# A change to a kernel

A Trainium2 kernel in raw Bass. Each change is traced through the code before it is run; then its result is given, and at the end why.

## The inputs

From the reference program:

~~~python
D_MODEL = 1024
BATCH = 1
SEQ = 256
DEPTH = 2
DEC_BATCH = 8
DEC_SEQ = 1
PAST_LEN = 2048
PAGE_SIZE = 128
N_META = 16
NH_M = 4
DH_M = 128
W_M = NH_M * DH_M
MLSTM_CHUNK = 128
C_CONV = 512
CONV_W = 31
H_A = 8
KV_A = 2
DH_A = 64
ROT_DIM = DH_A // 4
ROPE_THETA = 500000.0
WINDOW = 128
ATTN_BLOCK = WINDOW
D_FF = 2816
FFN_CONV_W = 3
IN_SIZES = (W_M, W_M, W_M, NH_M, NH_M, W_M, C_CONV, C_CONV, H_A * DH_A, KV_A * DH_A, KV_A * DH_A, 3 * D_MODEL)
IN_COLS = sum(IN_SIZES)
RMS_EPS = 1e-6
LN_EPS = 1e-5
kernel_name = "hybrid_mlstm_conformer_swa_step"
_drawn_inputs = setup_inputs
def setup_inputs(seed: int = 0) -> dict:
    key = jax.random.key(seed)
    ks = list(jax.random.split(key, 40))
    def nrm(shape, scale):
        return scale * jax.random.normal(ks.pop(), shape, jnp.float32)
    wb = min(WINDOW, PAST_LEN)
    d = {}
    d['x_prompt'] = nrm((BATCH, SEQ, D_MODEL), 1.0)
    d['x_sample'] = nrm((DEC_BATCH, DEC_SEQ, D_MODEL), 1.0)
    d['state_mlstm_c'] = nrm((DEPTH, DEC_BATCH, NH_M, DH_M, DH_M), 0.05)
    d['state_mlstm_n'] = nrm((DEPTH, DEC_BATCH, NH_M, DH_M), 0.1)
    d['state_mlstm_m'] = nrm((DEPTH, DEC_BATCH, NH_M), 1.0)
    d['state_conv'] = nrm((DEPTH, DEC_BATCH, CONV_W - 1, C_CONV), 0.5)
    d['cache_swa_k'] = nrm((DEPTH, DEC_BATCH, wb, KV_A, DH_A), 1.0)
    d['cache_swa_v'] = nrm((DEPTH, DEC_BATCH, wb, KV_A, DH_A), 1.0)
    d['state_ffn_conv'] = nrm((DEPTH, DEC_BATCH, FFN_CONV_W - 1, D_FF), 1.0)
    d['meta_tokens'] = nrm((N_META, D_MODEL), 1.0)
    d['norm1_g'] = 1.0 + nrm((DEPTH, D_MODEL), 0.02)
    d['w_in'] = nrm((DEPTH, D_MODEL, IN_COLS), D_MODEL ** -0.5)
    d['b_igate'] = nrm((DEPTH, NH_M), 0.1)
    d['b_fgate'] = 3.0 + nrm((DEPTH, NH_M), 0.5)
    d['w_mlstm_out'] = nrm((DEPTH, W_M, D_MODEL), W_M ** -0.5)
    d['w_dconv'] = nrm((DEPTH, CONV_W, C_CONV), CONV_W ** -0.5)
    d['b_dconv'] = nrm((DEPTH, C_CONV), 0.02)
    d['ln_conv_g'] = 1.0 + nrm((DEPTH, C_CONV), 0.02)
    d['ln_conv_b'] = nrm((DEPTH, C_CONV), 0.02)
    d['w_conv_out'] = nrm((DEPTH, C_CONV, D_MODEL), C_CONV ** -0.5)
    d['attn_sinks'] = nrm((DEPTH, H_A), 0.5)
    d['w_attn_out'] = nrm((DEPTH, H_A * DH_A, D_MODEL), (H_A * DH_A) ** -0.5)
    d['b_merge'] = nrm((DEPTH, 3 * D_MODEL), 0.02)
    d['w_out'] = nrm((DEPTH, D_MODEL, D_MODEL), D_MODEL ** -0.5)
    d['norm2_g'] = 1.0 + nrm((DEPTH, D_MODEL), 0.02)
    d['w_ffn_gate'] = nrm((DEPTH, D_MODEL, D_FF), D_MODEL ** -0.5)
    d['w_ffn_up'] = nrm((DEPTH, D_MODEL, D_FF), D_MODEL ** -0.5)
    d['w_ffn_conv'] = nrm((DEPTH, FFN_CONV_W, D_FF), FFN_CONV_W ** -0.5)
    d['b_ffn_conv'] = nrm((DEPTH, D_FF), 0.02)
    d['w_ffn_down'] = nrm((DEPTH, D_FF, D_MODEL), D_FF ** -0.5)
    d['final_norm_g'] = 1.0 + nrm((D_MODEL,), 0.02)
    return d
def setup_inputs(seed=0):
    import zlib
    import numpy as np
    out = dict(_drawn_inputs(seed))
    spreads = {}
    factors = {'attn_sinks': 5.553, 'b_merge': 3.838, 'final_norm_g': 2.797}
    for name, (base, spread) in spreads.items():
        noise = np.random.default_rng([zlib.crc32(name.encode()), seed]).standard_normal(out[name].shape)
        drawn = base * np.exp(spread * noise) if base else spread * noise
        out[name] = __import__('jax').numpy.asarray(drawn.astype(out[name].dtype))
    for name, factor in factors.items():
        out[name] = (out[name] * factor).astype(out[name].dtype)
    return out
~~~

## The kernel

This version passes the check below. Parts that the changes do not touch are left out, as marked.

~~~python
from contextlib import ExitStack
import numpy as np
import concourse.bass as bass
from concourse import mybir
F32 = mybir.dt.float32
F32R = mybir.dt.float32r
ALU = mybir.AluOpType
ACT = mybir.ActivationFunctionType
AX = mybir.AxisListType
P = 128
D_MODEL = 1024
SEQ = 256
# ... lines 13 to 18 left out
W_M = NH_M * DH_M
C_CONV = 512
CONV_W = 31
HIST = CONV_W - 1
H_A = 8
KV_A = 2
R_A = H_A // KV_A
DH_A = 64
ROT_DIM = DH_A // 4
ROPE_THETA = 500000.0
# ... lines 29 to 32 left out
LN_EPS = 1e-5
NP = N_META + SEQ
T = NP + NS
KD = D_MODEL // P
KC = C_CONV // P
# ... lines 38 to 69 left out
def constants():
# ... lines 71 to 78 left out
    inv = np.power(np.float32(ROPE_THETA), -np.arange(half, dtype=np.float32) / half).astype(np.float32)
    ang = (pos[None, :] * inv[:, None]).astype(np.float32).astype(np.float64)
# ... lines 81 to 104 left out
def weight_pieces():
    out = []
    def add(kind, i, nk, ncol, tiles, k0=0):
        out.append((kind, i, nk, ncol, tiles, k0))
    for kind, count in (("glub", 4), ("glua", 4), ("ka", 1), ("va", 1), ("qa", 4)):
        for i in range(count):
            add(kind, i, KD, P, [(kind, i)])
    add("if", 0, KD, 8, [("if", 0)])
# ... lines 113 to 119 stand in the diff
        add("out", i, KD, P, [("out", i)])
    for i in range(KF):
# ... lines 122 to 129 left out
PIECES = weight_pieces()
N_PIECES = len(PIECES)
SLOTS = 6
AHEAD = 4
assert N_PIECES % SLOTS == 0
# ... lines 135 to 141 stand in the diff
LAST_RUN = {(kind, t): r for r, (n, kind, t) in enumerate(RUNS)}
FIRST_RUN = {(kind, t): r for r, (n, kind, t) in reversed(list(enumerate(RUNS)))}
TILES = sorted(LAST_RUN, key=lambda k: LAST_RUN[k])
TILE_NO = {k: i for i, k in enumerate(TILES)}
ON_ACT = ("glub", "ka", "va", "qa", "km", "vm", "qm", "o", "g")
ACT_NO, DVE_NO = {}, {}
for _k in TILES:
    _d = ACT_NO if _k[0] in ON_ACT else DVE_NO
    _d[_k] = len(_d)
DMAS = [2 if k[0] in ("qa", "yc") or k[:2] == ("qm", 0) else 1 for k in PIECES]
RAW_THROUGH = []
for _n in range(N_PIECES):
# ... lines 154 to 156 left out
for _kind in ("out", "down"):
    for _t in range(KD):
        _n = RUNS[LAST_RUN[_kind, _t]][0] + (1 if _t < KD - 1 else 0)
# ... lines 160 to 165 stand in the diff
        return nk
# ... lines 167 to 171 left out
MASKS_THROUGH = [1, 2, 4, 6, 8, 10]
# ... lines 173 to 175 left out
def program(nc, ins, outs):
# ... lines 177 to 180 left out
    with ExitStack() as ctx:
# ... lines 182 to 196 left out
        zone = {}
# ... lines 198 to 200 left out
        def at(name, shape, offset_floats, dt=F32):
            size = int(np.prod(shape[1:]))
            assert offset_floats + size <= arena_floats, (name, offset_floats, size)
            zone[name] = (offset_floats, offset_floats + size)
            return nc.alloc_sbuf_tensor_at(name, shape, dt, offset=arena_at + 4 * offset_floats)
        TK = KC * T
        gates = at("gates", [P, 24, T], 0)
# ... lines 208 to 217 left out
        merged = at("merged", [P, KD, T], o)
        u_pad = at("u_pad", [P, KC, HIST + NP], o)
# ... lines 220 to 246 left out
        assert o <= zone["cache_k_rows"][0]
        prod = at("prod", [P, 2, T], zb)
        squares = at("squares", [P, 4, T], zb)
        vd = at("vd", [NS, NS, P], zone["cache_v_rows"][0])
        conv_rows = at("conv_rows", [HIST, C_CONV], zone["scores"][0])
        conv_rows_s = at("conv_rows_s", [NS, C_CONV], zone["scores"][0] + C_CONV)
        kv_rows = at("kv_rows", [P, 4 * P], zone["probs_t"][0])
        o = zone["va_rows"][0]
# ... lines 255 to 257 left out
        km_rows = at("km_rows", [P, 3, W_M], o); o += 3 * W_M
# ... lines 259 to 281 left out
        dw_b = at("dw_b", [P, NH_M, 2 * NS], o); o += 2 * NH_M * NS
# ... lines 283 to 288 stand in the diff
        p_keys = at("p_keys", [P, 64], o); o += 64
# ... lines 290 to 292 left out
        gate_buf = at("gate_buf", [P, 4, T], zone["o_sig"][0])
        last_gates = at("last_gates", [P, 10, KF], zone["ml_hi"][0])
        gate_rows = at("gate_rows", [110, 2, P], zone["ml_hi"][0] + 224)
# ... lines 296 to 301 left out
        ps_tile = [ctx.enter_context(nc.psum_tensor(f"ps_tile{i}", [P, 512], F32)) for i in range(3)]
        work = [ctx.enter_context(nc.psum_tensor(f"work{i}", [P, 512], F32)) for i in range(5)]
# ... lines 304 to 310 left out
        def sem(name, per_layer, before=0):
# ... lines 312 to 314 left out
        def value(name, l, k):
            per_layer, before = counts[name]
            return l * per_layer + before + k
# ... lines 318 to 320 left out
        raw_in = [sem(f"raw_in{i}", RAW_THROUGH[N_PIECES - SLOTS + i]) for i in range(SLOTS)]
# ... lines 322 to 334 left out
        runs_done = sem("runs_done", N_RUNS, 6)
# ... lines 336 to 349 left out
        ln_summed = sem("ln_summed", 2)
# ... lines 351 to 364 left out
        w_hi_ready = sem("w_hi_ready", N_PIECES)
# ... lines 366 to 381 left out
        ln_std = sem("ln_std", 1)
# ... lines 383 to 400 left out
        took_dve = sem("took_dve", len(DVE_NO), KD)
# ... lines 402 to 416 left out
        masked = sem("masked", MASKS_THROUGH[-1])
# ... lines 418 to 421 left out
        ln_inv = sem("ln_inv", 5)
# ... lines 423 to 436 left out
        w_split = [sem(f"w_split{i}", SPLIT_THROUGH[N_PIECES - SLOTS + i]) for i in range(SLOTS)]
# ... lines 438 to 478 left out
        def _(sp):
# ... lines 480 to 486 left out
            with nc.sync.Fori(0, DEPTH) as l:
# ... lines 488 to 525 left out
                def load_c(h):
                    if h == 0:
                        sp.wait_ge(att_lo_ready, value("att_lo_ready", l, 3))
                    if h >= 2:
                        sp.compute_val(value("nums_done", l, h - 1))
                        sp.wait_ge(c_stored[h % 2], value(f"c_stored{h % 2}", l, 16 * (h // 2)))
                        sp.wait_ge(nums_done, value("nums_done", l, h - 1))
                    sp.dma_start(c_head[h % 2][:, :, :], state_c[l, :, h].rearrange("b k v -> k b v")).then_inc(c_in[h % 2], 16)
                def store_c(h):
                    sp.wait_ge(c_new, value("c_new", l, 2 * h + 2))
                    sp.dma_start(s_c[l, :, h].rearrange("b k v -> k b v"), c_head[h % 2][:, :, :]).then_inc(c_stored[h % 2], 16)
# ... lines 537 to 551 left out
                def store_c_prompt():
                    sp.wait_ge(c_prompt_ready, value("c_prompt_ready", l, 4))
                    sp.dma_start(p_c[l, 0].rearrange("h k v -> k h v"), c_prompt[:, :, :]).then_inc(stored, 16)
                def store_n():
# ... lines 556 to 565 left out
                def stores_done():
                    sp.compute_val(value("kv_stored", l, 64))
                    sp.compute_val(value("stored", l, 16 * STORES))
                    sp.compute_val(value("runs_done", l, RUNS_THROUGH[N_PIECES - 2 - SLOTS]))
                    sp.wait_ge(conv_stored, value("conv_stored", l, 32))
                    sp.wait_ge(c_stored[0], value("c_stored0", l, 32))
                    sp.wait_ge(c_stored[1], value("c_stored1", l, 32))
# ... lines 573 to 581 stand in the diff
                        move()
                    used = RUNS_THROUGH[n - SLOTS] if n >= SLOTS else RUNS_THROUGH[n - SLOTS + N_PIECES] - N_RUNS
                    sp.wait_ge(runs_done, value("runs_done", l, used))
                    for dst, src in weight_source(l, n):
                        sp.dma_start(dst, src).then_inc(raw_in[n % SLOTS], 16)
# ... lines 587 to 592 left out
        def _(pe):
# ... lines 594 to 596 left out
            for c in range(KD):
                if c >= 4:
                    pe.wait_ge(took_dve, c - 3)
# ... lines 600 to 613 left out
            pe.wait_ge(took_dve, 5)
# ... lines 615 to 617 left out
            with nc.tensor.Fori(0, DEPTH) as l:
# ... lines 619 to 629 left out
                def project(pieces):
                    runs = []
                    for n in pieces:
# ... lines 633 to 636 left out
                        for j, tile in enumerate(tiles):
# ... lines 638 to 641 left out
                            if opens and t >= 3:
# ... lines 643 to 645 left out
                                else:
                                    pe.wait_ge(took_dve, value("took_dve", l, DVE_NO[old] + 1))
# ... lines 648 to 689 left out
                def turn_new_conv():
                    pe.wait_ge(took_dve, value("took_dve", l, DVE_NO["glua", KC - 1] + 1))
# ... lines 692 to 703 left out
                def rotate():
                    pe.wait_ge(hist_ready, value("hist_ready", l, 3))
                    pe.wait_ge(took_act, value("took_act", l, ACT_NO["qa", 3] + 1))
                    for i, bank in enumerate((0, 3, 4, 1, 2)):
                        if bank == 1:
                            pe.wait_ge(keys_ready, value("keys_ready", l, 2))
                        src = qa_t[:, i, :] if i < R_A else ka_t[:, :]
                        mm(work[bank][:, 0:T], con("rot"), src, start=True, stop=True).then_inc(rotated, 1)
                def move_f():
                    pe.wait_ge(took_dve, value("took_dve", l, DVE_NO["if", 0] + 1))
# ... lines 714 to 752 left out
                def score_unit(u):
# ... lines 754 to 763 left out
                def turn_probs(u):
# ... lines 765 to 778 left out
                def values_unit(u):
# ... lines 780 to 791 left out
                def turn_ml(i):
                    t0, n = BLOCKS[i]
                    bk, bv = ((0, 1), (2, 3), (0, 1))[i]
                    if i == 0:
                        pe.wait_ge(took_act, value("took_act", l, ACT_NO["vm", 3] + 1))
                        pe.wait_ge(masked, value("masked", l, MASKS_THROUGH[-1]))
# ... lines 798 to 807 left out
                def turn_a_wt():
                    pe.wait_ge(dw_ready, value("dw_ready", l, 2))
                    pe.wait_ge(att_lo_ready, value("att_lo_ready", l, 3))
                    for i, (t0, n) in enumerate(BLOCKS):
                        for c, row in ((8 * i, a_row), (8 * i + 4, wt_row)):
                            mm(work[4][0:n, c:c + 4], row[:, t0:t0 + n], ident[0:4, 0:4], start=True, stop=True)
                def spread_dw():
                    for h in range(NH_M):
                        m = mm(work[4][:, 32 + 16 * h:48 + 16 * h], con("sel", 4)[:, h * P:(h + 1) * P], cdw_row[:, NP:NP + 2 * NS],
                               start=True, stop=True)
                    m.then_inc(dw_spread, 1)
# ... lines 819 to 827 left out
                def outer(i):
                    h, half = divmod(i, 2)
                    pe.wait_ge(vd_ready, value("vd_ready", l, h + 1))
                    if i == 0:
                        pe.wait_ge(sk_rows_ready, value("sk_rows_ready", l, 2))
                    else:
                        pe.wait_ge(c_new, value("c_new", l, i))
                    mm(work[3][:, 0:512], dk_rows[:, h * P:(h + 1) * P],
                       vd[:, 4 * half:4 * half + 4, :].rearrange("p b v -> p (b v)"), start=True, stop=True).then_inc(outer_done, 1)
                def nums_sample(h):
                    pe.wait_ge(c_new, value("c_new", l, 2 * h + 2))
                    for b in range(NS):
                        m = mm(work[4][:, T + h * NS + b:T + h * NS + b + 1], c_head[h % 2][:, b, :], qm_t[:, h, NP + b:NP + b + 1],
                               start=True, stop=True)
                    m.then_inc(nums_done, 1)
                def score_ml(h):
# ... lines 844 to 852 left out
                def nums_prompt(h):
# ... lines 854 to 861 left out
                    k = [km_rows[0:ns, blk, h * P:(h + 1) * P] for blk, ns, _, _, _ in SOURCES]
# ... lines 863 to 875 left out
                def sum_conv():
# ... lines 877 to 881 left out
                    m.then_inc(ln_summed, 1)
                def sum_conv_squares():
# ... lines 884 to 886 left out
                    m.then_inc(ln_summed, 1)
# ... lines 888 to 894 left out
                def spread_inverse():
                    pe.wait_ge(dots_inv, value("dots_inv", l, 2))
                    pe.wait_ge(ln_std, value("ln_std", l, 1))
# ... lines 898 to 902 left out
                def turn_gates():
                    pe.wait_ge(last_gate_kept, value("last_gate_kept", l, KF))
                    for half in range(2):
                        m = turn(work[1][0:110, half * P:(half + 1) * P],
# ... lines 907 to 968 stand in the diff
            for i, (t0, n) in enumerate(Y_BLOCKS):
# ... lines 970 to 982 left out
            eng.wait_ge(runs_done, value("runs_done", l, LAST_RUN[tile] + 1))
        @block.scalar
        def _(act):
            go = nc.scalar.activation
            def root_mean(w_sum, n, eps, src, dst, signal):
                act.wait_ge(*w_sum)
                go(dst, src, ACT.Sqrt, bias=eps, scale=1.0 / n).then_inc(signal, 1)
            for c in range(KD):
                act.wait_ge(took_dve, c + 1)
# ... lines 992 to 994 left out
            with nc.scalar.Fori(0, DEPTH) as l:
# ... lines 996 to 999 left out
                def norm(k):
                    root_mean((squares_summed, value("squares_summed", l, KD * k)), D_MODEL, RMS_EPS, work[0][:, 0:T], rms[:, :], rms_ready)
# ... lines 1002 to 1009 left out
                def take(tile):
                    kind, t = tile
                    src = ps_tile[TILE_NO[tile] % 3]
                    if kind == "gate":
# ... lines 1014 to 1016 left out
                        go(last_gates[:, :, t], src[:, T - 10:T], ACT.Copy).then_inc(last_gate_kept, 1)
                        go(gate_buf[:, t % 4, :], src[:, 0:T], ACT.Identity, bias=vcol("b_ffn", t),
# ... lines 1019 to 1023 left out
                    src = src[:, 0:T]
                    if kind == "glub":
                        o = go(sig_b[:, t, :], src, ACT.Sigmoid)
# ... lines 1027 to 1037 left out
                def square(kind, t):
                    k = (KD if kind == "down" else 0) + t
                    act.wait_ge(took_dve, value("took_dve", l, DVE_NO[kind, t] + 1))
# ... lines 1041 to 1077 left out
                def take_sample_scores():
                    act.wait_ge(s_scored, value("s_scored", l, 1))
                    go(s_keys[:, 0:32], work[1][:, P:P + 32], ACT.Copy)
                    go(s_keys[:, 32:64], work[2][:, P:P + 32], ACT.Copy).then_inc(s_keys_ready, 1)
                def exp_sample():
                    act.wait_ge(s_max, value("s_max", l, 6))
                    go(s_rows[:, 0:WINDOW + 1], s_rows[:, 0:WINDOW + 1], ACT.Exp, bias=samp_small[:, 1:2],
                       accum_out=samp_small[:, 2:3]).then_inc(s_exp, 1)
                    go(samp_small[:, 3:4], sink_s, ACT.Exp, bias=samp_small[:, 1:2]).then_inc(s_exp, 1)
                def take_sample_probs():
                    act.wait_ge(s_turned, value("s_turned", l, 2))
                    go(p_keys[:, :], work[1][:, P:P + 64], ACT.Copy).then_inc(s_p_ready, 1)
# ... lines 1090 to 1092 left out
                def exp_unit(u):
# ... lines 1094 to 1102 left out
                def take_probs(u):
# ... lines 1104 to 1111 left out
                def block_att_hi(blk):
                    q0, nq = BLOCKS[blk]
                    act.wait_ge(pv_done, value("pv_done", l, 2 * blk + 2))
                    go(att_hi[:, :, q0:q0 + nq], work[4][:, 0:R_A * nq].rearrange("p (j q) -> p j q", j=R_A), ACT.Copy)\
                        .then_inc(att_hi_ready, 1)
# ... lines 1117 to 1124 left out
                def exp_decay(h):
                    act.wait_ge(decay_arg, value("decay_arg", l, 3 * h + 3))
                    go(decay_d[:, 0:416], decay_d[:, 0:416], ACT.Exp, scale=-1.0).then_inc(decay_ready, 1)
                    go(decay_d[0:N_META, 416:432], decay_d[0:N_META, 416:432], ACT.Exp, scale=-1.0).then_inc(decay_ready, 1)
                def take_nums(h):
                    act.wait_ge(num_done, value("num_done", l, h + 1))
                    go(num_all[:, h, 0:NP], work[2][:, 0:NP], ACT.Copy).then_inc(num_ready, 1)
                    go(c_prompt[:, h, :], work[2][:, NP:NP + P], ACT.Copy).then_inc(c_prompt_ready, 1)
                    go(n_all[:, 32 + h:33 + h], work[2][:, NP + P:NP + P + 1], ACT.Copy).then_inc(n_kept, 1)
# ... lines 1134 to 1136 left out
                def silu_conv():
                    for c in range(KC):
                        act.wait_ge(ln_inv, value("ln_inv", l, c + 2))
                        go(uc[:, c, :], uc[:, c, :], ACT.Silu, bias=vcol("ln_b", c)).then_inc(conv_silu, 1)
                    for c in range(KC):
                        act.wait_ge(conv_silu, value("conv_silu", l, c + 1))
                        go(conv_hi[:, c, :], uc[:, c, :], ACT.Copy).then_inc(conv_hi_ready, 1)
# ... lines 1144 to 1158 left out
                def merged_his(n):
                    for kind, t in PIECES[n][4]:
                        act.wait_ge(merged_ready, value("merged_ready", l, KD + t + 1))
                        go(h_hi[:, t, :], merged[:, t, :], ACT.Copy).then_inc(merged_hi_ready, 1)
                def silus(n):
                    for _, t in PIECES[n][4]:
                        act.wait_ge(took_dve, value("took_dve", l, DVE_NO["gate", t] + 1))
                        go(gate_buf[:, t % 4, :], gate_buf[:, t % 4, :], ACT.Silu).then_inc(gate_silu, 1)
                def act_his(n):
                    for _, t in PIECES[n][4]:
                        act.wait_ge(took_dve, value("took_dve", l, DVE_NO["up", t] + 1))
# ... lines 1170 to 1173 left out
                split_hi(0)
                norm(0)
# ... lines 1176 to 1182 stand in the diff
                        if LAST_RUN[tile] < RUNS_THROUGH[n]:
                            take(tile)
                    if n + AHEAD < N_PIECES:
                        split_hi(n + AHEAD)
                    for kind, t in PIECES[n][4]:
# ... lines 1188 to 1235 stand in the diff
                    if kind == "gate":
                        silus(n)
# ... lines 1238 to 1241 left out
            root_mean((squares_summed, value("squares_summed", DEPTH, 0)), D_MODEL, RMS_EPS, work[0][:, 0:T], rms[:, :], rms_ready)
# ... lines 1243 to 1248 left out
        def _(pool):
            tt = nc.gpsimd.tensor_tensor
            with nc.gpsimd.Fori(0, DEPTH) as l:
                def split_lo(n):
                    nk, ncol = PIECES[n][2], PIECES[n][3]
                    if dve_share(nk, ncol) < nk:
                        pool.wait_ge(w_hi_ready, value("w_hi_ready", l, n + 1))
                        r, h, lo = split_views(n, dve_share(nk, ncol), nk)
                        tt(lo, r, h.bitcast(F32), ALU.subtract).then_inc(w_split[n % SLOTS], 1)
                def scale_c(h):
                    pool.wait_ge(c_in[h % 2], value(f"c_in{h % 2}", l, 16 * (h // 2 + 1)))
                    pool.wait_ge(dk_ready, value("dk_ready", l, 1))
                    c = c_head[h % 2][:, :, :]
                    tt(c, c, dw_b[:, h, NS:2 * NS].unsqueeze(2).to_broadcast([P, NS, P]), ALU.mult).then_inc(c_scaled, 1)
                def spread_v(h):
                    if h == 0:
                        pool.wait_ge(sk_rows_ready, value("sk_rows_ready", l, 2))
                    else:
                        pool.wait_ge(outer_done, value("outer_done", l, 2 * h))
                    tt(vd[:, :, :], v_rows_s[:, h * P:(h + 1) * P].unsqueeze(1).to_broadcast([NS, NS, P]),
                       ident[0:NS, 0:NS].unsqueeze(2).to_broadcast([NS, NS, P]), ALU.mult).then_inc(vd_ready, 1)
# ... lines 1270 to 1272 left out
                        tt(num_all[:, h, :], num_all[:, h, :], o_sig[:, h, :], ALU.mult).then_inc(num_gated, 1)
# ... lines 1274 to 1286 stand in the diff
            tt, ts, stt = nc.vector.tensor_tensor, nc.vector.tensor_scalar, nc.vector.scalar_tensor_tensor
            dve.wait_ge(const_in, 16)
            for c in range(KD):
                dve.wait_ge(x_turned, c + 1)
                dve.tensor_copy(x[:, c, :], work[c % 4][:, 0:T]).then_inc(took_dve, 1)
            dve.wait_ge(tables_in, 16)
            def inverse_root(w):
                dve.wait_ge(rms_ready, w)
                dve.reciprocal(rms_inv[:, :], rms[:, :]).then_inc(rms_inv_ready, 1)
            with nc.vector.Fori(0, DEPTH) as l:
                def split_lo(n):
                    nk, ncol = PIECES[n][2], PIECES[n][3]
                    dve.wait_ge(w_hi_ready, value("w_hi_ready", l, n + 1))
                    r, h, lo = split_views(n, 0, dve_share(nk, ncol))
                    tt(lo, r, h.bitcast(F32), ALU.subtract).then_inc(w_split[n % SLOTS], 1)
                def norm(k):
                    inverse_root(value("rms_ready", l, k + 1))
                    if k == 0:
                        split_lo(1)
                        split_lo(2)
# ... lines 1307 to 1318 left out
                def take(tile):
                    kind, t = tile
                    if tile not in DVE_NO:
                        return
                    bank = ps_tile[TILE_NO[tile] % 3]
                    src = bank[:, 0:T]
                    tile_ready(dve, l, tile)
                    if kind == "glua":
                        dve.wait_ge(took_act, value("took_act", l, ACT_NO["glub", t] + 1))
                        tt(u_pad[:, t, HIST:HIST + NP], src[:, 0:NP], sig_b[:, t, 0:NP], ALU.mult)
                        o = tt(u_new[:, t, :], src[:, NP:T], sig_b[:, t, NP:T], ALU.mult)
# ... lines 1330 to 1344 stand in the diff
                        buf = gate_buf[:, t % 4, :]
# ... lines 1346 to 1348 left out
                        stt(buf[:, 1:NP], src[:, 0:NP - 1], vcol("w_ffn", KF + t), buf[:, 1:NP], ALU.mult, ALU.add).then_inc(gate_conv, 1)
# ... lines 1350 to 1352 left out
                        o = stt(buf[:, 2:NP], src[:, 0:NP - 2], vcol("w_ffn", t), buf[:, 2:NP], ALU.mult, ALU.add)
                    elif kind == "up":
# ... lines 1355 to 1361 stand in the diff
                    for i in range(first, min(first + count, KC * CONV_W)):
                        tap, c = divmod(i, KC)
                        w, dst, src = vcol("w_dconv", i), uc[:, c, 0:NP], u_pad[:, c, tap:tap + NP]
                        if tap == 0:
                            if c == 0:
                                dve.wait_ge(took_dve, value("took_dve", l, DVE_NO["glua", KC - 1] + 1))
                                dve.wait_ge(pad_zero, value("pad_zero", l, 1))
                            ts(dst, src, w, vcol("b_dconv", c), ALU.mult, ALU.add).then_inc(tap_done, 1)
                        else:
                            dve.wait_ge(tap_done, value("tap_done", l, i - KC + 1))
                            stt(dst, src, w, dst, ALU.mult, ALU.add).then_inc(tap_done, 1)
# ... lines 1373 to 1424 left out
                def softmax_sample_1():
# ... lines 1426 to 1437 left out
                def softmax_sample_2():
# ... lines 1439 to 1442 left out
                    dve.reciprocal(sm[:, 5:6], sm[:, 4:5]).then_inc(s_max, 1)
# ... lines 1444 to 1447 left out
                def output_sample():
                    dve.wait_ge(s_pv_done, value("s_pv_done", l, 1))
                    tt(att_s[:, :, :], work[1][:, P + 64:P + 96].rearrange("p (j b) -> p j b", j=R_A),
                       va_t[:, NP:T].unsqueeze(1).to_broadcast([P, R_A, NS]), ALU.mult).then_inc(s_out, 1)
# ... lines 1452 to 1457 stand in the diff
                    blk, g, q0, nq, k0, nk, per_bank = units_of(u)
# ... lines 1459 to 1466 left out
                    for bank in range(R_A // per_bank):
                        c = bank * per_bank * nk
                        stt(scores[0:nq, u % 2, c:c + per_bank * nk].rearrange("p (j k) -> p j k", j=per_bank),
                            work[bank][0:nq, 0:per_bank * nk].rearrange("p (j k) -> p j k", j=per_bank), DH_A ** -0.5,
                            mask.unsqueeze(1).to_broadcast([nq, per_bank, nk]), ALU.mult, ALU.add).then_inc(masked, 1)
                    dve.wait_ge(masked, value("masked", l, MASKS_THROUGH[u]))
# ... lines 1473 to 1480 left out
                def softmax_unit_2(u):
# ... lines 1482 to 1486 left out
                    dve.reciprocal(sm[0:nq, 8:12], sm[0:nq, 8:12]).then_inc(unit_p, 1)
# ... lines 1488 to 1490 left out
                def block_att_lo(blk):
                    q0, nq = BLOCKS[blk]
                    dve.wait_ge(att_hi_ready, value("att_hi_ready", l, blk + 2))
                    tt(att_lo[:, :, q0:q0 + nq], work[4][:, 0:R_A * nq].rearrange("p (j q) -> p j q", j=R_A),
                       att_hi[:, :, q0:q0 + nq].bitcast(F32), ALU.subtract).then_inc(att_lo_ready, 1)
# ... lines 1496 to 1499 left out
                def km_weighted(i):
# ... lines 1501 to 1503 left out
                    tt(km_rows[0:n, i, :].rearrange("p (h d) -> p h d", h=NH_M),
# ... lines 1505 to 1517 left out
                def decay_args(h):
                    dve.wait_ge(ml_scored, value("ml_scored", l, h + 1))
                    if h >= 1:
                        dve.wait_ge(dots_done, value("dots_done", l, h))
                    for blk, ns, t0, nt, c in SOURCES:
                        stt(decay_d[0:ns, c:c + nt], work[0][0:ns, t0:t0 + nt], a_wt[0:ns, blk, h:h + 1], con("pmask", ns)[:, 0:nt],
                            ALU.subtract, ALU.add).then_inc(decay_arg, 1)
                def decayed_scores(h):
                    dve.wait_ge(decay_ready, value("decay_ready", l, 2 * h + 2))
                    tt(decay_d[:, 0:416], decay_d[:, 0:416], work[1][:, 0:416], ALU.mult).then_inc(ml_p_ready, 1)
                    tt(decay_d[0:N_META, 416:432], decay_d[0:N_META, 416:432], work[1][0:N_META, 416:432], ALU.mult)\
                        .then_inc(ml_p_ready, 1)
                def add_outer(i):
                    h, half = divmod(i, 2)
                    dve.wait_ge(outer_done, value("outer_done", l, i + 1))
                    dve.wait_ge(c_scaled, value("c_scaled", l, h + 1))
                    c = c_head[h % 2][:, 4 * half:4 * half + 4, :].rearrange("p b v -> p (b v)")
                    tt(c, c, work[3][:, :], ALU.add).then_inc(c_new, 1)
                def centre():
                    dve.wait_ge(ln_summed, value("ln_summed", l, 1))
# ... lines 1538 to 1546 stand in the diff
                def conv_los():
# ... lines 1548 to 1550 left out
                def invert_dots():
# ... lines 1552 to 1554 left out
                    dve.reciprocal(km_t[:, 2, :], km_t[:, 2, :]).then_inc(dots_inv, 1)
# ... lines 1556 to 1563 left out
                def merged_los(n):
                    for kind, t in PIECES[n][4]:
                        dve.wait_ge(merged_hi_ready, value("merged_hi_ready", l, t + 1))
                        tt(h_lo[:, t, :], merged[:, t, :], h_hi[:, t, :].bitcast(F32), ALU.subtract).then_inc(merged_lo_ready, 1)
# ... lines 1568 to 1571 left out
                split_lo(0)
                norm(0)
                split_lo(3)
# ... lines 1575 to 1631 stand in the diff
                        taps((n - CONV_FROM) * TAPS_A_STEP, TAPS_A_STEP)
# ... lines 1633 to 1640 left out
OUTPUTS = [(1, SEQ, D_MODEL), (NS, 1, D_MODEL)] + [
    shape for b, prompt in ((1, True), (NS, False)) for shape in (
        (DEPTH, b, NH_M, DH_M, DH_M), (DEPTH, b, NH_M, DH_M), (DEPTH, b, NH_M), (DEPTH, b, HIST, C_CONV),
# ... lines 1644 to 1653 left out
        ins.append(nc.dram_tensor(name, a.shape, F32, kind="ExternalInput").ap())
# ... lines 1655 to 1659 left out
~~~

## The check

Each version is built for the chip and then run in the instruction-level simulator with its race detector on. The run must end, and the outputs must be finite and agree with the reference within bounds. A version can fail by a data race, a semaphore race, a deadlock, NaN or inf, wrong values, a read of memory that it has not written, or a refusal by the build. The simulator fills memory that was never written with NaN and refuses most reads of bytes that still belong to an earlier tile. The race detector takes semaphore waits and drains, with what follows from them, as order. Queue order serves between TensorE's matmuls and transposes, except in the row-tile case below; on another engine it does not order a compute instruction's write after an earlier compute instruction's read, whatever the distance. It also counts as data races, when nothing orders them, two engines on one PSUM bank and 32-partition quadrant, reads included; two matmuls from different row tiles of one tiling mode into one bank and quadrant; and two Pool instructions in which different Q7 cores both read or both write the same 16 partitions, the cores being counted from each operand's start partition. A wait on an engine's compute instruction covers its earlier compute instructions. Most reads of SBUF or PSUM bytes last written under another tensor's name are refused, padding included.

## Change 1, to the kernel above

~~~diff
--- before.py
+++ after.py
@@ -113,7 +113,7 @@
     for kind, count in (("km", 4), ("vm", 4), ("qm", 4), ("o", 4), ("g", 24)):
         for i in range(count):
             add(kind, i, KD, P, [(kind, i)])
-    for kind in ("yb", "yc", "ya"):
+    for kind in ("yc", "yb", "ya"):
         for i in range(4):
             add(kind, i, KC, 2 * P, [(kind, 2 * i), (kind, 2 * i + 1)])
     for i in range(KD):
@@ -135,7 +135,6 @@
 W_COLS = {"glub": GLU_B, "glua": GLU_A, "ka": K_A, "va": K_A + P, "if": IF_G, "km": K_M, "vm": V_M, "qm": Q_M,
           "o": O_G, "g": G_PRE}
 STEP = {(p[0], p[1]): n for n, p in reversed(list(enumerate(PIECES)))}
-STAGE = [(n - 1) // 2 if n < 14 and n % 2 else n // 2 if n >= 14 and n % 2 == 0 else -1 for n in range(N_PIECES)]
 RUNS = [(n, kind, t) for n, p in enumerate(PIECES) for kind, t in p[4]]
 N_RUNS = len(RUNS)
 RUNS_THROUGH = [sum(1 for r in RUNS if r[0] <= n) for n in range(N_PIECES)]
@@ -160,6 +159,12 @@
         SUM_AFTER.setdefault(max(_n, STEP["out", 3]), []).append((_kind, _t))
 UNITS = [(blk, g) for blk in range(3) for g in range(2)]
 CONV_FROM, TAPS_A_STEP = 8, 4
+SCORES_AT = [21 + 2 * u for u in range(6)]
+TURN_AT = [s + 3 for s in SCORES_AT]
+VALUES_AT = [s + 5 for s in SCORES_AT]
+ML_AT = [43 + 2 * h for h in range(4)]
+OUTER_AT = [44, 45, 46, 47, 50, 51, 52, 53]
+NUMS_AT = [OUTER_AT[2 * h + 1] + 1 for h in range(4)]
 POOL_K = 4
 def dve_share(nk, ncol):
     if ncol == 8:
@@ -283,6 +288,7 @@
         c_prompt = at("c_prompt", [P, NH_M, P], o); o += W_M
         assert o <= zone["cache_k_rows"][0]
         n_rows = at("n_rows", [36, P], zone["km_rows"][0])
+        conv_std = at("conv_std", [P, 2, T], zone["km_rows"][0] + P)
         o = zone["o_sig"][0]
         s_keys = at("s_keys", [P, 2 * R_A * NS], o); o += 64
         s_rows = at("s_rows", [64, WINDOW + 8], o); o += WINDOW + 8
@@ -573,9 +579,9 @@
                     sp.wait_ge(kv_stored, value("kv_stored", l, 64))
                     sp.wait_ge(stored, value("stored", l, 16 * STORES))
                 other = {0: [load_vectors], 6: [load_states], 14: [store_conv], 24: [store_kv], 28: [store_m],
-                         42: [lambda: load_c(0), lambda: load_c(1)],
-                         48: [lambda: store_c(0)], 50: [lambda: load_c(2)], 52: [lambda: store_c(1)], 54: [lambda: load_c(3)],
-                         56: [lambda: store_c(2)], 60: [store_c_prompt], 64: [lambda: store_c(3)], 68: [store_n],
+                         43: [lambda: load_c(0), lambda: load_c(1)],
+                         50: [lambda: store_c(0)], 52: [lambda: load_c(2), lambda: store_c(1)], 54: [lambda: load_c(3)],
+                         57: [lambda: store_c(2)], 59: [lambda: store_c(3)], 60: [store_c_prompt], 64: [store_n],
                          90: [shift_windows], 132: [store_ffn], N_PIECES - 2: [stores_done]}
                 for n in range(N_PIECES):
                     for move in other.get(n, ()):
@@ -907,62 +913,63 @@
                                  last_gates[:, 5 * half:5 * half + 5, :].rearrange("p t c -> p (t c)"), ident)
                     m.then_inc(gates_turned, 1)
                 for n in range(N_PIECES):
-                    stage = STAGE[n]
+                    if n in SCORES_AT[1:]:
+                        pe.wait_ge(masked, value("masked", l, MASKS_THROUGH[SCORES_AT.index(n) - 1]))
                     if n in GROUPS:
                         project([n, n + 1, n + 2])
                     elif n - 1 not in GROUPS and n - 2 not in GROUPS:
                         project([n])
                     for kind, t in SUM_AFTER.get(n, ()):
                         sum_squares(t, value("sq_act", l, (KD if kind == "down" else 0) + t + 1))
-                    if stage == 2:
+                    if n == 5:
                         turn_conv_history()
-                    if stage == 3:
+                    if n == 8:
                         turn_new_conv()
+                    if n == 9:
                         turn_keys()
-                    if stage == 6:
+                    if n == 14:
                         rotate()
-                    if stage == 7:
+                    if n == 15:
                         move_f()
-                    if stage == 8:
+                    if n == 16:
                         turn_kv()
                         score_sample()
-                    if stage == 9:
+                    if n == 17:
                         turn_sample_scores()
-                    if stage == 10:
+                    if n == 19:
                         turn_sample_probs()
-                    if stage == 11:
+                    if n == 20:
                         values_sample()
-                    if 13 <= stage < 19:
-                        values_unit(stage - 13)
-                    if 12 <= stage < 18:
-                        turn_probs(stage - 12)
-                    if 11 <= stage < 17:
-                        score_unit(stage - 11)
-                    if stage == 18:
+                    if n in VALUES_AT:
+                        values_unit(VALUES_AT.index(n))
+                    if n in TURN_AT:
+                        turn_probs(TURN_AT.index(n))
+                    if n in SCORES_AT:
+                        score_unit(SCORES_AT.index(n))
+                    if n == 39:
+                        turn_a_wt()
+                        spread_dw()
                         turn_ml(0)
                         turn_ml(1)
-                        turn_a_wt()
-                        spread_dw()
-                    if stage == 19:
+                    if n == 41:
                         turn_ml(2)
                         turn_sample_ml()
-                    if 22 <= stage < 30 and stage % 2 == 0:
-                        nums_sample((stage - 22) // 2)
-                    if 20 <= stage < 28:
-                        outer(stage - 20)
-                    if 21 <= stage < 25:
-                        nums_prompt(stage - 21)
-                    if 20 <= stage < 24:
-                        score_ml(stage - 20)
-                    if stage == 24:
+                    if n in NUMS_AT:
+                        nums_sample(NUMS_AT.index(n))
+                    if n in OUTER_AT:
+                        outer(OUTER_AT.index(n))
+                    if n - 2 in ML_AT:
+                        nums_prompt(ML_AT.index(n - 2))
+                    if n in ML_AT:
+                        score_ml(ML_AT.index(n))
+                    if n == 51:
                         sum_conv()
-                    if stage == 25:
+                    if n == 53:
                         sum_conv_squares()
-                    if stage == 26:
                         spread_m()
-                    if stage == 28:
+                    if n == 55:
                         turn_n()
-                    if stage == 29:
+                    if n == 58:
                         spread_inverse()
                     if n == STEP["down", 1]:
                         turn_gates()
@@ -1176,7 +1183,6 @@
                 split_hi(3)
                 take_ffn_history()
                 for n in range(N_PIECES):
-                    stage = STAGE[n]
                     if n == STEP["gate", 0]:
                         norm(1)
                     for tile in PIECES[n][4]:
@@ -1188,48 +1194,49 @@
                         if kind in ("out", "down") and LAST_RUN[kind, t] < RUNS_THROUGH[n]:
                             square(kind, t)
                     kind = PIECES[n][0]
-                    if stage == 2:
+                    if n == 6:
                         take_history()
-                    if stage == 3:
+                    if n == 9:
                         take_conv_rows()
+                    if n == 10:
                         take_keys()
-                    if stage == 8:
+                    if n == 16:
                         log_forget()
+                        take_sample_scores()
                         take_kv()
-                        take_sample_scores()
+                    if n == 18:
+                        exp_sample()
+                    if n == 19:
+                        take_sample_probs()
+                    if n == 21:
                         weights_ml()
-                    if stage == 9:
-                        exp_sample()
-                    if stage == 10:
-                        take_sample_probs()
-                    if stage == 11:
                         sample_att_hi()
-                    if stage in (14, 16, 18):
-                        block_att_hi((stage - 14) // 2)
-                    if 12 <= stage < 18:
-                        take_probs(stage - 12)
-                    if 11 <= stage < 17:
-                        exp_unit(stage - 11)
-                    if stage == 18:
+                    if n - 1 in SCORES_AT:
+                        exp_unit(SCORES_AT.index(n - 1))
+                    if n in TURN_AT:
+                        take_probs(TURN_AT.index(n))
+                    if n - 1 in VALUES_AT[1::2]:
+                        block_att_hi(VALUES_AT.index(n - 1) // 2)
+                    if n == 40:
                         take_ml_rows(0)
                         take_ml_rows(1)
-                    if stage == 19:
+                    if n == 42:
                         take_ml_rows(2)
                         take_sample_ml()
-                    if 21 <= stage < 25:
-                        take_nums(stage - 21)
-                    if 20 <= stage < 24:
-                        exp_decay(stage - 20)
-                    if stage == 24:
+                    if n - 1 in ML_AT:
+                        exp_decay(ML_AT.index(n - 1))
+                    if n - 3 in ML_AT:
+                        take_nums(ML_AT.index(n - 3))
+                    if n == 52:
                         square_conv()
-                    if stage == 25:
-                        root_mean((ln_summed, value("ln_summed", l, 2)), C_CONV, LN_EPS, work[1][:, 0:T], u_pad[:, 0, 0:T], ln_std)
-                        silu_conv()
-                    if stage == 28:
+                    if n == 54:
+                        root_mean((ln_summed, value("ln_summed", l, 2)), C_CONV, LN_EPS, work[1][:, 0:T], conv_std[:, 0, :], ln_std)
+                    if n == 56:
                         sample_nums()
                         denominators()
                         take_n()
-                    if stage == 29:
+                        silu_conv()
+                    if n == 60:
                         ml_his()
                     if kind == "ya":
                         merged_his(n)
@@ -1274,13 +1281,12 @@
                 for n in range(AHEAD):
                     split_lo(n)
                 for n in range(N_PIECES):
-                    stage = STAGE[n]
                     if n + AHEAD < N_PIECES:
                         split_lo(n + AHEAD)
-                    if stage in (19, 21, 23, 25):
-                        scale_c((stage - 19) // 2)
-                        spread_v((stage - 19) // 2)
-                    if stage == 28:
+                    if n + 2 in OUTER_AT[0::2]:
+                        scale_c(OUTER_AT.index(n + 2) // 2)
+                        spread_v(OUTER_AT.index(n + 2) // 2)
+                    if n == 57:
                         gate_nums()
         @block.vector
         def _(dve):
@@ -1330,15 +1336,15 @@
                     elif kind == "if":
                         dve.wait_ge(tiny_in, value("tiny_in", l, 16 * 5))
                         o = ts(if_rows[:, :], bank[0:8, 0:T], bias_if, None, ALU.add)
-                    elif kind == "yb":
-                        o = tt(merged[:, t, :], src, gates[:, KD + t, :], ALU.mult)
-                    elif kind in ("yc", "ya"):
-                        u = t if kind == "yc" else KD + t
+                    elif kind == "yc":
+                        o = tt(merged[:, t, :], src, gates[:, 2 * KD + t, :], ALU.mult)
+                    elif kind in ("yb", "ya"):
+                        u = t if kind == "yb" else KD + t
                         if u >= 2:
                             dve.wait_ge(merged_ready, value("merged_ready", l, u - 1))
                         else:
-                            dve.wait_ge(took_dve, value("took_dve", l, DVE_NO["yb", KD - 1] + 1))
-                        o = tt(prod[:, t % 2, :], src, gates[:, (2 * KD if kind == "yc" else 0) + t, :], ALU.mult)
+                            dve.wait_ge(took_dve, value("took_dve", l, DVE_NO["yc", KD - 1] + 1))
+                        o = tt(prod[:, t % 2, :], src, gates[:, (KD if kind == "yb" else 0) + t, :], ALU.mult)
                     elif kind in ("out", "down"):
                         o = tt(x[:, t, :], x[:, t, :], src, ALU.add)
                     elif kind == "gate":
@@ -1355,7 +1361,7 @@
                         dve.wait_ge(gate_silu, value("gate_silu", l, t + 1))
                         o = tt(gate_buf[:, t % 4, :], gate_buf[:, t % 4, :], src, ALU.mult)
                     o.then_inc(took_dve, 1)
-                    if kind in ("yc", "ya"):
+                    if kind in ("yb", "ya"):
                         dve.wait_ge(took_dve, value("took_dve", l, DVE_NO[tile] + 1))
                         tt(merged[:, t, :], merged[:, t, :], prod[:, t % 2, :], ALU.add).then_inc(merged_ready, 1)
                 def taps(first, count):
@@ -1452,6 +1458,7 @@
                     dve.wait_ge(s_out, value("s_out", l, 1))
                     tt(att_s[:, :, :], att_s[:, :, :], work[2][:, 2 * P:2 * P + 32].rearrange("p (j b) -> p j b", j=R_A), ALU.add)\
                         .then_inc(s_out, 1)
+                def sample_att_lo():
                     dve.wait_ge(att_hi_ready, value("att_hi_ready", l, 1))
                     tt(att_lo[:, :, NP:T], att_s[:, :, :], att_hi[:, :, NP:T].bitcast(F32), ALU.subtract).then_inc(s_lo, 1)
                 def softmax_unit_1(u):
@@ -1538,9 +1545,9 @@
                     for c in range(KC):
                         stt(uc[:, c, :], work[0][:, 0:T], -1.0 / C_CONV, uc[:, c, :], ALU.mult, ALU.add).then_inc(centred, 1)
                 def norm_conv():
-                    inv = u_pad[:, 1, 0:T]
+                    inv = conv_std[:, 1, :]
                     dve.wait_ge(ln_std, value("ln_std", l, 1))
-                    dve.reciprocal(inv, u_pad[:, 0, 0:T]).then_inc(ln_inv, 1)
+                    dve.reciprocal(inv, conv_std[:, 0, :]).then_inc(ln_inv, 1)
                     dve.wait_ge(ln_inv, value("ln_inv", l, 1))
                     for c in range(KC):
                         stt(uc[:, c, :], uc[:, c, :], vcol("ln_g", c), inv, ALU.mult, ALU.mult).then_inc(ln_inv, 1)
@@ -1575,57 +1582,58 @@
                 nc.vector.memset(u_pad[:, :, 0:HIST], 0.0).then_inc(pad_zero, 1)
                 for n in range(N_PIECES):
                     kind = PIECES[n][0]
-                    stage = STAGE[n]
                     if n == STEP["gate", 0]:
                         norm(1)
                     for tile in PIECES[n][4]:
                         if LAST_RUN[tile] < RUNS_THROUGH[n]:
                             take(tile)
-                    if stage == 4:
+                    if n + AHEAD < N_PIECES:
+                        split_lo(n + AHEAD)
+                    if n == 10:
                         conv_sample()
-                    if stage == 6:
+                    if n == 14:
                         rope()
                         self_products()
-                    if stage == 8:
+                    if n == 17:
+                        softmax_sample_1()
+                    if n == 18:
+                        softmax_sample_2()
+                    if n == 19:
                         row_stage()
-                    if stage == 9:
-                        softmax_sample_1()
-                        softmax_sample_2()
-                    if stage == 11:
+                    if n == 20:
                         output_sample()
-                    if 12 <= stage < 18:
-                        softmax_unit_2(stage - 12)
-                    if stage in (14, 16, 18):
-                        block_att_lo((stage - 14) // 2)
-                    if 11 <= stage < 17:
-                        softmax_unit_1(stage - 11)
-                    if stage == 18:
+                    if n - 2 in SCORES_AT:
+                        softmax_unit_2(SCORES_AT.index(n - 2))
+                    if n == 22:
+                        sample_att_lo()
+                    if n - 1 in VALUES_AT[1::2]:
+                        block_att_lo(VALUES_AT.index(n - 1) // 2)
+                    if n in SCORES_AT:
+                        softmax_unit_1(SCORES_AT.index(n))
+                    if n == 39:
                         take_a_wt()
                         sample_dk()
                         km_weighted(0)
                         km_weighted(1)
-                    if stage == 19:
+                    if n == 41:
                         km_weighted(2)
-                    if 20 <= stage < 24:
-                        decay_args(stage - 20)
-                    if 20 <= stage < 28:
-                        add_outer(stage - 20)
-                    if 20 <= stage < 24:
-                        decayed_scores(stage - 20)
-                    if stage == 24:
+                    if n in ML_AT:
+                        decay_args(ML_AT.index(n))
+                    if n in OUTER_AT:
+                        add_outer(OUTER_AT.index(n))
+                    if n - 1 in ML_AT:
+                        decayed_scores(ML_AT.index(n - 1))
+                    if n == 51:
                         centre()
-                    if stage == 25:
+                    if n == 55:
                         norm_conv()
-                    if stage == 26:
+                    if n == 57:
                         conv_los()
-                    if stage == 28:
                         invert_dots()
-                    if stage == 29:
+                    if n == 59:
                         divide_nums()
                     if kind == "ya":
                         merged_los(n)
-                    if n + AHEAD < N_PIECES:
-                        split_lo(n + AHEAD)
                     if kind == "up":
                         act_los(n)
                     if CONV_FROM <= n < CONV_FROM + 31:
~~~

### Trace

1. Hunks in order.
 - `weight_pieces`: order becomes yc, yb, ya.
 - `STAGE` goes. Tables arrive: `SCORES_AT` 21,23..31; `TURN_AT` 24,26..34; `VALUES_AT` 26,28..36; `ML_AT` 43,45,47,49; `OUTER_AT` 44-47 and 50-53; `NUMS_AT` 46,48,52,54.
 - `conv_std` [P,2,T] is put at `km_rows`+P.
 - SP: `load_c`, `store_c` and `store_n` move.
 - PE: steps re-indexed, a `masked` wait before `project`, `turn_a_wt`/`spread_dw` ahead of `turn_ml`.
 - ACT: steps re-indexed; the root goes to `conv_std`; `silu_conv` moves to 56.
 - Pool: `scale_c`/`spread_v` at 42,44,48,50; `gate_nums` at 57.
 - DVE: yc opens `merged`, yb and ya add through `prod`; `sample_att_lo` is split off; `norm_conv` uses `conv_std`; `split_lo(n+4)` precedes the stage work.

2. Piece numbers. glub 0-3, glua 4-7, ka 8, va 9, qa 10-13, if 14, km 15-18, vm 19-22, qm 23-26, o 27-30, g 31-54, yc 55-58, yb 59-62, ya 63-66. `STEP`, `RUNS`, `DVE_NO` and `DMAS` are computed from `PIECES`, so counts follow the swap.

3. Does `conv_std` fit, and who else uses its bytes? T = 16+256+8 = 280, so 560 floats, at 128..688 of `km_rows`' 1536. `n_rows` holds 0..128, so the two are disjoint. The last `km_rows` readers are `nums_prompt` matmuls, the fourth at PE 51. ACT writes `conv_std[:, 0, :]` at 54 after `ln_summed` 2, incremented at PE 53, and a wait on a PE instruction covers its earlier ones. DVE reads half 0 after `ln_std`; it writes half 1 after `ln_std`, which follows PE 53. The `stt` reads wait for `ln_inv` 1. Both halves are written under their own name, so this closes.

4. Does writing `merged` at 55 collide with `u_pad`? They share offset `o`. DVE's tap reads end at piece 38 (31 times 4 = 124 = KC*CONV_W). DVE queue order alone gives no write-after-read order. `centre()` at 51 waits `ln_summed` 1, and the sum needs the finished taps; its own wait is in lines 877-881, left out. The std and inverse no longer live in `u_pad`. `merged` is 2240 floats against 1208, and the layout after it is left out.

5. Merge arithmetic. yc takes gates `2*KD + t`, yb takes `KD + t`, ya takes `t`: each branch keeps its gate. yb 0 and 1 wait for yc 7; from u=2, `merged_ready` u-1 frees `prod[t % 2]`. ya has u = 8+t. Every `merged[t]` exists before it is added to, and `merged_his` still waits `KD+t+1`.

6. Attention, u=0: PE score 21, DVE mask 21, ACT exp 22, DVE second half 23, PE turn 24, ACT take 24, PE values 26. u=1 starts at 23; PE first waits `masked` 1, reached at DVE 21. u=5: score 31 waits `masked` 8, turn 34, values 36. At DVE 25 `softmax_unit_1(2)` refills `scores` slot 0; score 2 at PE 25 is behind turn 0 at PE 24. Scores use at most `work[0..1]` (mask counts 1,1,2,2,2,2). Block copies run at 29, 33, 37, after values 28, 32, 36. The indices give blocks 0, 1, 2.

7. Sample chain: scores PE 16, ACT 16, PE 17, DVE 17, exp ACT 18, DVE 18, PE 19, ACT 19, PE 20, DVE 20, ACT 21, DVE 22. Each consumer sits at the same or a later index than its producer. Could the earlier `split_lo` close a cycle? DVE n then needs ACT's `split_hi(n+4)`, so ACT through n-1. `exp_sample` 18 needs DVE 17, `sample_att_hi` 21 needs DVE 20, `silu_conv` 56 needs DVE 55, `exp_decay` needs DVE one index earlier. No cycle shows.

8. `move_f` at PE 15 waits `took_dve` for `if`, which DVE takes at 14. `rope` formerly ran at 13, before that take; now it runs at 14, after it. Can `move_f` write a `work` bank that `rope` still reads? That wait no longer covers `rope`. The Trainium skill's PSUM page makes a TensorE write and a VectorE read in one bank and quadrant a collision. The bank and further waits of `move_f` are in lines 714-752, left out. It stays possible, not shown.

9. mLSTM set-up. PE 39 turns `a_wt` first into `work[4]`, after `att_lo_ready` 3 (DVE 37), so the last reads of that bank are done. Banks 0-3 follow: `masked` 10 frees 0 and 1. `spread_dw` increments after the `a_wt` matmuls, so moving both together keeps their order.

10. Decay heads. h=0: score PE 43, `decay_args` DVE 43, exp ACT 44, product DVE 44, `nums_prompt` PE 45, take ACT 46. h=1: DVE 45 waits `dots_done` 1 from PE 45; PE 45 first needs `c_new` 1 from DVE 44, which exists. h=3: score 49, `nums_prompt` 51, take 52. At PE 51 `nums_prompt(3)` precedes `sum_conv`, so `work[0]` follows its DVE readers through the product.

11. Does the c ring deadlock? Pool 42 waits `c_in0` 16 from SP 43, which needs runs through 36 and `att_lo_ready` 3 (DVE 37) before it. PE 44 outer 0, DVE 44; PE 45 outer 1, DVE 45. Pool 44's `spread_v(1)` waits `outer_done` 2 (PE 45), and PE 46 then gets `vd_ready` 2. Pool 48 waits for `load_c(2)` at SP 52: it needs `store_c(0)` at SP 50 (`c_new` 2) and `nums_done` 1 (PE 46). SP 51 needs runs through 45. PE 50 may block meanwhile without holding SP. `store_c(1)` needs `c_new` 4 from DVE 47. Pool 50 waits `load_c(3)` at SP 54, with `nums_done` 2 from PE 48 and `store_c(1)` queued at SP 52. `spread_v(3)` needs `outer_done` 6, PE 51; outer 7 is PE 53. SP 57 and 59 need `c_new` 6 and 8, from DVE 51 and 53. No cycle.

12. Tail. Squares ACT 52, sum PE 53, root ACT 54, norm DVE 55, silu ACT 56, los DVE 57, before yb at PE 59. Denominators ACT 56, inverse DVE 57, spread PE 58, divide DVE 59, `ml_his` ACT 60, before ya at 63. `store_c_prompt` at SP 60 follows ACT 52; `store_n` at SP 64 follows ACT 56.

13. Weighing. No printed line yields a certain fault. The riskiest visible access is `conv_std` over `km_rows`, closed by the `ln_summed` 2 wait. What remains is the lost cover between `rope` and `move_f`, which would be a PSUM race if no left-out wait closes it. The forecast is a pass, with that race as the main alternative.

Verdict before the run: it passes the check (chance of passing: 66 in 100).

### Result

The version passed the check.

## Why change 1 passed

A near version failed with a data race:

~~~text
RaceCondition: Single-core race (core 0)
WRITE(merged_64) without proper synchronization with prior op WRITE(u_pad_65) which is Activation instruction #219, but this WRITE is only synchronized with Activation instructions through #218.
Prior Instruction I-6963 : ACT Activation wait:S[ln_summed]>=R[Activation_tmp_6465] out=[dt.float32@u_pad_65_set:[[1208, 128], [1, 280]]] in=[dt.float32@work1_set:[[512, 128], [1, 280]], 0.00001, 0.001953125, 0] func=ActivationFunctionType.Sqrt  update:S[ln_std]++1
[cut]
~~~

From that version to this one:

~~~diff
--- before.py
+++ after.py
@@ -289,4 +289,5 @@
         assert o <= zone["cache_k_rows"][0]
         n_rows = at("n_rows", [36, P], zone["km_rows"][0])
+        conv_std = at("conv_std", [P, 2, T], zone["km_rows"][0] + P)
         o = zone["o_sig"][0]
         s_keys = at("s_keys", [P, 2 * R_A * NS], o); o += 64
@@ -1230,5 +1231,5 @@
                         square_conv()
                     if n == 54:
-                        root_mean((ln_summed, value("ln_summed", l, 2)), C_CONV, LN_EPS, work[1][:, 0:T], u_pad[:, 0, 0:T], ln_std)
+                        root_mean((ln_summed, value("ln_summed", l, 2)), C_CONV, LN_EPS, work[1][:, 0:T], conv_std[:, 0, :], ln_std)
                     if n == 56:
                         sample_nums()
@@ -1545,7 +1546,7 @@
                         stt(uc[:, c, :], work[0][:, 0:T], -1.0 / C_CONV, uc[:, c, :], ALU.mult, ALU.add).then_inc(centred, 1)
                 def norm_conv():
-                    inv = u_pad[:, 1, 0:T]
+                    inv = conv_std[:, 1, :]
                     dve.wait_ge(ln_std, value("ln_std", l, 1))
-                    dve.reciprocal(inv, u_pad[:, 0, 0:T]).then_inc(ln_inv, 1)
+                    dve.reciprocal(inv, conv_std[:, 0, :]).then_inc(ln_inv, 1)
                     dve.wait_ge(ln_inv, value("ln_inv", l, 1))
                     for c in range(KC):
~~~

In the near version the standard deviation went to `u_pad[:, 0, 0:T]`, which starts at the same offset `o` as `merged`. `merged[:, 0, :]` therefore covers exactly those 280 floats.

On the Vector engine at piece 55, `take(tile)` runs before `norm_conv()`. Its yc branch, `o = tt(merged[:, t, :], src, ...)`, is thus issued before `dve.wait_ge(ln_std, ...)`. Nothing printed orders that write after the Sqrt that ACT issues at 54. The message says so: the `merged` write meets Activation instruction #219, synchronised only through #218, and #219 is the Sqrt that increments `ln_std`. Only the later of the two writes survives in those bytes, so either the `reciprocal` or `merged` would have taken wrong values (inferred, not run).

Before the change, stage 25 put `norm_conv` at piece 50, so its `ln_std` wait came before the first `merged` write at 55.

The new line `conv_std = at("conv_std", [P, 2, T], zone["km_rows"][0] + P)` moves both halves out of `merged`. The bytes are free by then: the last `nums_prompt` is at PE 51, and the Sqrt waits for `ln_summed` 2 from PE 53. It clears `n_rows`, floats 0 to 128, by starting at 128. The deciding rule comes from the check and the message: the detector orders engines by waits.

On a chip. No chip run of this version is shown, and a pass in the simulator leaves that open.

The trace in hindsight. Steps 3 and 4 decided it: `merged` shares offset `o` with `u_pad`, and "The std and inverse no longer live in `u_pad`". Step 4 did not say that `take` precedes `norm_conv` at piece 55, which is why the near version raced.



Step 8's doubt, the lost cover between `rope` and `move_f`, rested on left-out lines; the run reported no race there, so the passing version does not have that fault in the simulator. Step 4's wait inside `sum_conv` and the layout behind `u_pad`, and step 10's `dots_done` producer, also rested on left-out lines; the pass agrees with them.

To carry over. When a stage moves later and another tensor aliases its scratch, compare the new position with the aliasing tensor's first write, including the order of calls within one loop trip on that engine.
